# A change to a kernel

A Trainium2 kernel in Tile for eight cores. Each change is traced through the code before it is run; then its result is given, and at the end why.

## The inputs

From the reference program:

~~~python
D_MODEL = 1024
BATCH = 1
SEQ = 1024
DEPTH = 1
HEAD_DIM = 64
NSA_HEADS = 8
NSA_KV_HEADS = 2
NSA_GROUP = NSA_HEADS // NSA_KV_HEADS
CMP_BLOCK = 32
CMP_STRIDE = 16
CMP_HIDDEN = 256
SLC_BLOCK = 64
N_SELECT = 16
WINDOW = 512
NSA_Q_BLOCK = 64
N_BRANCH = 3
CONV_CHANNELS = 256
CONV_WIDTH = 31
GLA_HEADS = 4
GLA_KEY_DIM = 128
GLA_VALUE_DIM = 256
GLA_GATE_RANK = 16
GLA_TAU = 16.0
GLA_CHUNK = 64
REL_BUCKETS = 32
REL_MAX_DIST = 128
D_FF = -(-8 * D_MODEL // (3 * 256)) * 256
PLE_DIM = 256
EPS = 1e-6
NEG = -1e30
BIG = 1e30
D_MIX = NSA_HEADS * HEAD_DIM + CONV_CHANNELS + GLA_VALUE_DIM
IN_SPLITS = (
    NSA_HEADS * HEAD_DIM,
    NSA_KV_HEADS * HEAD_DIM, NSA_KV_HEADS * HEAD_DIM,
    NSA_KV_HEADS * HEAD_DIM, NSA_KV_HEADS * HEAD_DIM,
    NSA_KV_HEADS * HEAD_DIM, NSA_KV_HEADS * HEAD_DIM,
    NSA_HEADS * N_BRANCH,
    2 * CONV_CHANNELS,
    GLA_KEY_DIM, GLA_KEY_DIM, GLA_VALUE_DIM,
    GLA_GATE_RANK,
    GLA_VALUE_DIM,
)
D_IN = sum(IN_SPLITS)
~~~

The reference program's inputs, by name, type and shape, before any split over the cores:

~~~text
x: bfloat16 [1, 1024, 1024]
p: bfloat16 [1, 1, 1024, 256]
rel_bias: bfloat16 [32, 8]
mix_norm_g: bfloat16 [1, 1024]
w_in: bfloat16 [1, 1024, 2600]
w_out: bfloat16 [1, 1024, 1024]
cmp_pos_k: bfloat16 [1, 32, 64]
cmp_w1_k: bfloat16 [1, 2048, 256]
cmp_b1_k: bfloat16 [1, 256]
cmp_w2_k: bfloat16 [1, 256, 64]
cmp_pos_v: bfloat16 [1, 32, 64]
cmp_w1_v: bfloat16 [1, 2048, 256]
cmp_b1_v: bfloat16 [1, 256]
cmp_w2_v: bfloat16 [1, 256, 64]
conv_w: bfloat16 [1, 31, 256]
conv_b: bfloat16 [1, 256]
conv_ln_g: bfloat16 [1, 256]
conv_ln_b: bfloat16 [1, 256]
gla_w_alpha: bfloat16 [1, 16, 128]
gla_b_alpha: bfloat16 [1, 128]
gla_norm_g: bfloat16 [1, 256]
ffn_norm_g: bfloat16 [1, 1024]
ffn_w_gate: bfloat16 [1, 1024, 2816]
ffn_w_up: bfloat16 [1, 1024, 2816]
ffn_w_down: bfloat16 [1, 2816, 1024]
ple_norm_g: bfloat16 [1, 1024]
ple_w_gate: bfloat16 [1, 1024, 1024]
ple_w_proj: bfloat16 [1, 256, 1024]
final_norm_g: bfloat16 [1024]
~~~

## The kernel

This version passes the check below. Parts that the changes do not touch are left out, as marked.

~~~python
import math
import numpy as np
import ml_dtypes
import concourse.bass as bass
import concourse.tile as tile
from concourse import mybir
BF = mybir.dt.bfloat16
F32 = mybir.dt.float32
ACT = mybir.ActivationFunctionType
OP = mybir.AluOpType
AX = mybir.AxisListType
ALL8 = ("core_a", "core_b", "hbm")
GROUPS = [list(range(8))]
EPS = 1e-6
NEG = -1e30
# ... lines 16 to 33 left out
def _consts():
    bf = ml_dtypes.bfloat16
    i = np.arange(128)
    ident = (i[:, None] == i[None, :]).astype(np.float32)
    j128 = (i[:, None] + i[None, :] == 127).astype(np.float32)
    j63 = (i[:, None] + i[None, :] == 62).astype(np.float32)
    wk = np.where(i[None, :] >= i[:, None], NEG, 0.0)
# ... lines 41 to 43 left out
    cb = np.concatenate([ident, j128, j63, wk, wq, tri], axis=1).astype(bf)
    lo = (same & (i[:, None] > i[None, :])).astype(np.float32)
    cf = np.concatenate([tri / 16.0, lo / 16.0], axis=1).astype(np.float32)
    d = np.arange(2048) - 1023
    b = _bucket(d)
    oh = np.zeros((33, 2048), np.float32)
# ... lines 50 to 58 left out
def kernel(tc, ins, outs):
    nc = tc.nc
    V, S, P, T, Y = nc.vector, nc.scalar, nc.gpsimd, nc.tensor, nc.sync
    cb_np, cf_np, oh_np, ind_np = _consts()
    cb_d = nc.inline_tensor(cb_np, name="c_bf")
    cf_d = nc.inline_tensor(cf_np, name="c_f32")
    oh_d = nc.inline_tensor(oh_np, name="c_oh")
    ind_d = nc.inline_tensor(ind_np, name="c_ind")
    w3 = ins["w_in"][0].rearrange("(k p) c -> p k c", p=128)
    out = outs[0]
    vtab = nc.dram_tensor("vtab", [2048], BF)
    es = ExitStack()
    es.enter_context(tc.manual_schedule())
    main = es.enter_context(tc.tile_pool(name="main", bufs=1))
    wk = es.enter_context(tc.tile_pool(name="wk", bufs=2))
    wts = es.enter_context(tc.tile_pool(name="wts", bufs=1))
    psn = [tc.tile_pool(name="psA", bufs=8, space=bass.MemoryType.PSUM)]
    psp = [psn[0].__enter__()]
    def next_psum(name, last=False):
        psn[0].__exit__(None, None, None)
        psn[0] = tc.tile_pool(name=name, bufs=8, space=bass.MemoryType.PSUM, reuse_waits="tile")
        psp[0] = es.enter_context(psn[0]) if last else psn[0].__enter__()
# ... lines 81 to 91 stand in the diff
        t = wts.tile(shape, BF, tag="w", bufs=NW, name=name)
        Y.dma_start(out=t[:], in_=src)
        return t
    def colsrc(nm, c0, n):
        return ins[nm][0].rearrange("(k p) c -> p k c", p=128)[:, :, c0:c0 + n]
# ... lines 97 to 103 stand in the diff
            mm(pw[:], zw[:, 0:128], zw[:], True, True, True)
    xown = main.tile([128, 1024], BF, name="xown")
    Y.dma_start(out=xown[:], in_=ins["x"][0])
    vecA = main.tile([128, 128], BF, name="vecA")
    V.memset(vecA[:], 0.0)
    S.dma_start(out=vecA[0:8, :], in_=ins["mix_norm_g"][0].rearrange("(a b) -> a b", b=128))
    cb = main.tile([128, 768], BF, name="cb")
# ... lines 111 to 127 stand in the diff
    V.memset(rel[:], 1.0)
# ... lines 129 to 142 stand in the diff
        V.tensor_scalar(t[:], sumsq, scale, EPS, OP.mult, OP.add)
        r = wk.tile([128, w], F32, tag="rr%d" % w, bufs=4, name="rr")
        P.tensor_tensor(r[:], t[:], mhalf[:, 0:w], OP.pow)
        return r
    KV = at_.tile([128, 2, 8, 128], BF, name="KV")
    QK = at_.tile([128, 3, 8, 128], BF, name="QK")
    Vsw = at_.tile([128, 8, 134], BF, name="Vsw")
    HR = at_.tile([64, 8, 64], BF, name="HR")
    GA = at_.tile([128, 8, 65], F32, name="GA")
# ... lines 152 to 164 stand in the diff
    col = col_cm.__enter__()
    sems = list(col.sems)
    def xch(k, o, i, acquire, **kw):
        inc = col.remote_dma_broadcast_einops(o, i, remote_sem=sems[k], **kw)
        col.wait_inc(sems[k], inc, acquire=[acquire])
# ... lines 170 to 176 stand in the diff
    P.dma_start(out=vecs[32:64, 64:128], in_=ins["cmp_pos_v"][0])
    P.dma_start(out=vecs[0:1, 0:32], in_=ins["cmp_b1_k"][0:1, :])
    P.dma_start(out=vecs[0:1, 32:64], in_=ins["cmp_b1_v"][0:1, :])
# ... lines 180 to 189 stand in the diff
        for k in range(8):
            o = pa_[:, k * 128:(k + 1) * 128] if k < 5 else pb_[:, (k - 5) * 128:(k - 4) * 128]
            T.transpose(o, h[:, k * 128:(k + 1) * 128], ident)
        o = wk.tile([128, 8, 128], BF, tag="hT", bufs=2, name=name)
        V.tensor_tensor(o[:, 0:5, :], pa_[:, 0:640].rearrange("p (a b) -> p a b", a=5),
                        gcols[:, 0:5].unsqueeze(2).to_broadcast([128, 5, 128]), OP.mult)
        for k in range(5, 8):
            S.activation(o[:, k, :], pb_[:, (k - 5) * 128:(k - 4) * 128], ACT.Copy, scale=gcols[:, k:k + 1])
        return o
    warm(13)
    pt = sbank(BF, name="pt_vecA")
    T.transpose(pt[:, 0:128], vecA[:], ident)
# ... lines 202 to 211 stand in the diff
    DG = [wts.tile([128, 31, 128], BF, tag="w", bufs=NW, name="DG%d" % c) for c in range(2)]
    cols = main.tile([128, 128], F32, name="cols")
    posT = main.tile([128, 32], BF, name="posT")
    def build_dg(a, b, eng):
        for t in range(a, b):
            c = cols[:, 64 + (t % 31) * 2 + t // 31:65 + (t % 31) * 2 + t // 31]
            if eng is S:
                S.activation(DG[t // 31][:, t % 31, :], ident, ACT.Copy, scale=c)
            else:
                eng.tensor_scalar(DG[t // 31][:, t % 31, :], ident, c, None, OP.mult)
    skv = at_.tile([128, 2, 128], BF, name="skv")
    sv = at_.tile([128, 8, 134], BF, name="sv")
# ... lines 224 to 302 stand in the diff
            dst, src = sqk[:, 4 * t + o:4 * t + o + 3:2, 0, :], p3[o * 64:o * 64 + 64]
            if t == 0:
                V.tensor_scalar(dst, src, 0.125, None, OP.mult)
# ... lines 306 to 332 stand in the diff
    pown = main.tile([128, 256], BF, name="pown")
    wpp = [None]
    def ldp():
        wpp[0] = wload(ins["ple_w_proj"][0].rearrange("(k p) c -> p k c", p=128), [128, 2, 1024], "wpp")
    fg, fu, fd, wpg = [None] * 6, [None] * 6, [None] * 6, [None] * 2
    def ldg(c, ld=wload):
        n = 512 if c < 5 else 256
        fg[c] = ld(colsrc("ffn_w_gate", c * 512, n), [128, 8, n], "fg%d" % c)
    def ldu(c, ld=wload):
        n = 512 if c < 5 else 256
        fu[c] = ld(colsrc("ffn_w_up", c * 512, n), [128, 8, n], "fu%d" % c)
# ... lines 344 to 384 stand in the diff
    gkt = at_.tile([128, 128], F32, name="gkt")
    eb = at_.tile([128, 128], F32, name="eb")
    enb = at_.tile([128, 128], F32, name="enb")
# ... lines 388 to 392 left out
    def gla1b():
        pfm = bank(name="pfm")
        proj(pfm[:, 0:128], C3, 0)
        proj(pfm[:, 128:256], C3, 128)
        S.copy(gqk[:], pfm[:, 0:256])
    def gla1c():
        ptk = bank(name="ptk")
        for k in range(8):
            mm(ptk[:, 0:384], xT[:, k, :], C3[:, k, 128:512], k == 0, k == 7)
# ... lines 402 to 405 left out
    def gla1d():
# ... lines 407 to 415 left out
    def gla1e():
        pU = bank(name="pU")
        mm(pU[:], kd[:], gvz[:].rearrange("p a b -> p (a b)"), True, True)
        for h in range(4):
            r = slice(h * 32, h * 32 + 32)
            S.copy(U01[r, :, :], pU[:].rearrange("p (c f) -> p c f", c=2)[r, :, h * 64:h * 64 + 64])
        P.tensor_scalar(sg_[:, 0:64], U0, eb[:, 127:128], None, OP.mult)
        P.tensor_tensor(sg_[:, 0:64], sg_[:, 0:64], U01[:, 1, :], OP.add)
        P.tensor_tensor(sg_[:, 64:65], eb[:, 63:64], eb[:, 127:128], OP.mult)
        xch(4, GA[:], sg_[:], GA[:], repeat="R p f -> S p R f")
        P.tensor_scalar(qt[:], gqk[:, 0:128], 32.0 ** -0.5, None, OP.mult)
        P.tensor_tensor(qt[:], qt[:], eb[:], OP.mult)
        P.tensor_tensor(kt[:], gqk[:, 128:256], enb[:], OP.mult)
        for h in range(4):
            P.tensor_copy(qtz[h * 32:h * 32 + 32, h, :], qt[h * 32:h * 32 + 32, :])
    grg = main.tile([128, 256], F32, name="grg")
    def gla_gate():
        pgr = bank(name="pgr")
        for k in range(8):
            mm(pgr[:, 0:256], xT[:, k, :], C4[:, k, 16:272], k == 0, k == 7)
        e = wk.tile([128, 256], F32, tag="ge", name="ge")
# ... lines 437 to 443 stand in the diff
    def gla_scan():
        P.memset(Sx[:, 0, :], 0.0)
        for n in range(7):
            P.tensor_scalar(Sx[:, n + 1, :], Sx[:, n, :], GA[:, n, 64:65], None, OP.mult)
            P.tensor_tensor(Sx[:, n + 1, :], Sx[:, n + 1, :], GA[:, n, 0:64], OP.add)
        S0 = at_.tile([128, 2, 64], F32, name="S0")
        P.tensor_copy(S0[:, 0, :], Sx[:, bass.ds(pidp, 1), :].rearrange("p o f -> p (o f)"))
        P.tensor_scalar(S0[:, 1, :], S0[:, 0, :], eb[:, 63:64], None, OP.mult)
        P.tensor_tensor(S0[:, 1, :], S0[:, 1, :], U0, OP.add)
        for h in range(4):
            r = slice(h * 32, h * 32 + 32)
            P.tensor_copy(Sz[r, :, h * 64:h * 64 + 64], S0[r, :, :])
    aT = at_.tile([128, 4, 128], BF, name="aT")
    def gla2a():
        pa = bank(name="pa")
        mm(pa[:], kt[:], qtz[:].rearrange("p a b -> p (a b)"), True, True)
        V.tensor_tensor(aT[:], pa[:].rearrange("p (a b) -> p a b", a=4), TRI.unsqueeze(1).to_broadcast([128, 4, 128]), OP.mult)
    def gla2b():
        po = bank(name="pogla")
# ... lines 463 to 472 left out
    def gla2c():
# ... lines 474 to 480 left out
    def conv1():
        pc = bank(name="pconv")
# ... lines 483 to 485 left out
        S.activation(e[:], pc[:, 256:512], ACT.Tanh, scale=0.5)
        V.scalar_tensor_tensor(hT[:, :, 32:160], e[:].rearrange("p (a b) -> p a b", a=2), 1.0,
                               pc[:, 0:256].rearrange("p (a b) -> p a b", a=2), OP.add, OP.mult)
        xch(5, HH[:, 1:9], hT[:, :, 128:160], HH[:, 1:9], repeat="R p h t -> S p R h t")
        gate_on(hT[0:1, 1, 128:160])
# ... lines 491 to 496 left out
    def halo():
        P.tensor_copy(hT[:, :, 0:32], HH[:, bass.ds(pidp, 1), :, :].rearrange("p o h t -> p (o h) t"))
    cy = main.tile([128, 256], F32, name="cy")
    def conv2(h2):
        pcv = bank(name="pcv")
# ... lines 502 to 508 stand in the diff
        ldg(2)
        bst = main.tile([128, 6], F32, name="bst")
        V.bn_stats(bst[:], cy[:])
        mv = main.tile([128, 2], F32, name="mv")
        V.bn_aggr(mv[:], bst[:])
        cr = rstd_of(mv[:, 1:2], 1, 1.0)
        G["cv"] = (cy, mv, cr)
# ... lines 516 to 523 stand in the diff
        e2 = wk.tile([128, 256], F32, tag="ge", name="ge2")
        S.activation(e2[:], cy[:], ACT.Tanh)
        P.tensor_scalar(e2[:], e2[:], 1.0, None, OP.add)
        P.tensor_tensor(ycv, e2[:], cy[:], OP.mult)
    gate = Vsw[:, :, 130:133]
    sn = main.tile([128, 8, 64], BF, name="sn")
    Q = [QK[:, b, :, :].rearrange("p a b -> p (a b)") for b in range(3)]
    qa, KA = Q[0], (None, Q[1], Q[2])
    def cmp_kv():
        pk = bank(name="pkc")
        for r in range(8):
            mm(pk[0:64, 0:63], W2[:, r, 0, :], HR[:, r, 0:63], r == 0, r == 7)
        for r in range(8):
            mm(pk[0:63, 64:128], HR[:, r, 0:63], W2[:, r, 1, :], r == 0, r == 7)
        V.tensor_copy(kca[0:64, 0:63], pk[0:64, 0:63])
        S.copy(Vc[0:63, 0:64], pk[0:63, 64:128])
    def cmp_max():
        pc = bank(name="pc1")
        for i in range(8):
# ... lines 543 to 591 stand in the diff
            add = None
            if br == 0:
                add = (J63, HC[:, i * 128:(i + 1) * 128])
                mm(o, kca[:], qi, True, False, True)
            else:
                if j == i:
                    add = (J128, HT[:, 0:128])
                elif j == i - 1:
                    add = (J128, HT[:, 128:256])
                elif br == 2 and j == i - 4:
                    add = (ident, WK)
                mm(o, KA[br][:, j * 128:(j + 1) * 128], qi, True, add is None, True)
# ... lines 604 to 618 stand in the diff
        V.tensor_scalar(dn[:], pair[:, :, :, 64:65].rearrange("p a b c -> p a (b c)"), 1e-30, None, OP.max)
        V.reciprocal(dn[:], dn[:])
        V.tensor_tensor(dn[:], dn[:], gate[:, i0:i0 + 2, :], OP.mult)
        t0 = at_.tile([128, 2, 3, 64], F32, tag="t0", bufs=2, name="t0")
        V.tensor_tensor(t0[:], pair[:, :, :, 0:64], dn[:].unsqueeze(3).to_broadcast([128, 2, 3, 64]), OP.mult)
        t1 = at_.tile([128, 2, 64], F32, tag="t1", bufs=2, name="t1")
        E = V if i0 == 0 else P
        E.tensor_tensor(t1[:], t0[:, :, 0, :], t0[:, :, 1, :], OP.add)
        E.tensor_tensor(sn[:, i0:i0 + 2, :], t1[:], t0[:, :, 2, :], OP.add)
    def ple_proj():
        ptp = sbank(BF, n=1024, name="ptp")
        for k in range(2):
            T.transpose(ptp[:, k * 128:(k + 1) * 128], pown[:, k * 128:(k + 1) * 128], ident)
        pT_ = wk.tile([128, 256], BF, tag="pT_", bufs=1, name="pT_")
        V.tensor_copy(pT_[:], ptp[:, 0:256])
        for c in range(2):
            pb2 = sbank(name="ppp")
            for k in range(2):
                mm(pb2[:], pT_[:, k * 128:(k + 1) * 128], wpp[0][:, k, c * 512:(c + 1) * 512], k == 0, k == 1)
# ... lines 638 to 698 stand in the diff
    late = es.enter_context(tc.tile_pool(name="late", bufs=1, reuse_waits="tile"))
    def lload(src, shape, name):
        t = late.tile(shape, BF, tag="l", bufs=NL, name=name)
        Y.dma_start(out=t[:], in_=src)
        return t
    gate_on(RN[0:1, 7, :])
# ... lines 705 to 712 left out
    ldg(5)
    ldu(5)
    ldd(5)
# ... lines 716 to 722 stand in the diff
    V.tensor_copy(yT[:, 4:8, :], ptz[:, 0:512].rearrange("p (a b) -> p a b", a=4))
    ple_proj()
    px = [sbank(name="px%d" % c) for c in range(2)]
    for c in range(2):
        for k in range(4, 8):
            mm(px[c][:], yT[:, k, :], wo[c][:, k, :], k == 4, False)
    warm(4)
    pty = sbank(BF, n=1024, name="pty2")
    RNf = RN[:].rearrange("p a b -> p (a b)")
    for k in range(4):
        T.transpose(pty[:, k * 128:(k + 1) * 128], RNf[:, k * 128:(k + 1) * 128], ident)
    V.tensor_copy(yT[:, 0:4, :], pty[:, 0:512].rearrange("p (a b) -> p a b", a=4))
    x1 = wk.tile([128, 1024], F32, tag="xf", bufs=3, name="x1")
    junk2 = wk.tile([128, 1024], BF, tag="junk", bufs=1, name="junk2")
    def sumsq(x, c, ss):
        sl = slice(c * 512, c * 512 + 512)
# ... lines 739 to 747 left out
    for c in range(2):
        sl = slice(c * 512, c * 512 + 512)
# ... lines 750 to 785 left out
    x2 = wk.tile([128, 1024], F32, tag="xf", bufs=3, name="x2")
    x2b = wk.tile([128, 1024], BF, tag="hn", bufs=2, name="x2b")
    for c in range(2):
        sl = slice(c * 512, c * 512 + 512)
        V.tensor_tensor(x2[:, sl], pd[c][:], x1[:, sl], OP.add)
        S.copy(x2b[:, sl], x2[:, sl])
    warm(6)
    x2T = transp(x2b, cols[:, 16:24], "x2T")
# ... lines 794 to 796 left out
    r2h = main.tile([128, 1], F32, name="r2h")
    V.tensor_scalar(r2h[:], r2[:], 0.5, None, OP.mult)
    pgt = [sbank(name="pgt%d" % c) for c in range(2)]
    th = wk.tile([128, 1024], F32, tag="xf", bufs=3, name="th")
    x3 = wk.tile([128, 1024], F32, tag="xf", bufs=3, name="x3")
    x3g = main.tile([128, 1024], F32, name="x3g")
    for c in range(2):
        sl = slice(c * 512, c * 512 + 512)
        for k in range(8):
            mm(pgt[c][:], x2T[:, k, :], wpg[c][:, k, :], k == 0, k == 7)
        S.activation(th[:, sl], pgt[c][:], ACT.Tanh, scale=r2h[:])
# ... lines 808 to 814 stand in the diff
    for c in range(2):
        sl = slice(c * 512, c * 512 + 512)
        if c == 0:
            V.tensor_scalar(fin[:, sl], x3g[:, sl], r3[:], None, OP.mult)
        else:
            S.activation(fin[:, sl], x3g[:, sl], ACT.Copy, scale=r3[:])
        inc = col.remote_dma_broadcast_einops(evr[c][:], fin[:, sl], remote_sem=sems[c], repeat="R p f -> S p R f")
        col.wait_inc(sems[c], inc, acquire=[evr[c][:]])
    for c in range(2):
        Y.dma_start(out=ov[:, :, c * 512:c * 512 + 512], in_=evr[c][:])
    es.close()
~~~

## The check

Each version is built for the chip and then run in the instruction-level simulator with its race detector on. The run must end, and the outputs must be finite and agree with the reference within bounds. A version can fail by a data race, a semaphore race, a deadlock, NaN or inf, wrong values, a read of memory that it has not written, or a refusal by the build. The simulator fills memory that was never written with NaN and refuses most reads of bytes that still belong to an earlier tile. Tile gives a tile its slot at its first write; tiles of one tag take their slots in the order in which the code first writes them, while other ready work may be reordered; a deadlock over slots is found when the kernel is built. The race detector takes semaphore waits and drains, with what follows from them, as order. Queue order serves between TensorE's matmuls and transposes, except in the row-tile case below; on another engine it does not order a compute instruction's write after an earlier compute instruction's read, whatever the distance. It also counts as data races, when nothing orders them, two engines on one PSUM bank and 32-partition quadrant, reads included; two matmuls from different row tiles of one tiling mode into one bank and quadrant; and two Pool instructions in which different Q7 cores both read or both write the same 16 partitions, the cores being counted from each operand's start partition. A wait on an engine's compute instruction covers its earlier compute instructions. Most reads of SBUF or PSUM bytes last written under another tensor's name are refused, padding included.

## Change 1, to the kernel above

~~~diff
--- before.py
+++ after.py
@@ -81,11 +81,12 @@
     at_cm = tc.tile_pool(name="attn", bufs=1)
     at_ = at_cm.__enter__()
     def bank(dt=F32, n=512, name=None, tag="bk"):
-        return psp[0].tile([128, n], dt, tag=tag, bufs=2 if tag == "p2" else 1, name=name or "pst")
+        return psp[0].tile([128, n], dt, tag=tag, bufs=2, name=name or "pst")
     def sbank(dt=F32, n=512, name=None):
         return psp[0].tile([128, n], dt, tag="b", bufs=8, name=name or "pst")
     def big(name):
-        return psp[0].tile([128, 1024], F32, tag="bb", bufs=2, name=name)
+        return psp[0].tile([128, 1024], F32, tag="bb", bufs=nbig[0], name=name)
+    nbig = [3]
     def mm(o, l, r, st, sp, skip=False):
         T.matmul(o, l, r, start=st, stop=sp, skip_group_check=skip)
     def wload(src, shape, name):
@@ -97,7 +98,6 @@
     zw = main.tile([128, 512], BF, name="zw")
     V.memset(zw[:], 0.0)
     ow = main.tile([128, 512], BF, name="ow")
-    V.memset(ow[:], 1.0)
     def warm(n):
         pw = sbank(name="pw")
         for _ in range(n):
@@ -111,17 +111,16 @@
     Y.dma_start(out=cb[:], in_=cb_d[:, :])
     ident, J128, J63 = cb[:, 0:128], cb[:, 128:256], cb[:, 256:384]
     WK, WQ, TRI = cb[:, 384:512], cb[:, 512:640], cb[:, 640:768]
-    ident = cb[:, 0:128]
     def bcast(eng, nm, n, src):
         t = main.tile([128, n], BF, name="bc_" + nm)
         eng.dma_start(out=t[:], in_=src.to_broadcast([128, n]))
         return t
     sqk = wts.tile([64, 8, 3, 128], BF, tag="w", bufs=NW, name="sqk")
-    C0 = wload(w3[:, :, 512:896], [128, 8, 384], "C0")
-    C1 = wload(w3[:, :, 896:1304], [128, 8, 408], "C1")
-    C2 = wload(w3[:, :, 0:512], [128, 8, 512], "C2")
+    CB = wload(w3[:, :, 768:1152], [128, 8, 384], "CB")
+    CQ = wload(w3[:, :, 0:512], [128, 8, 512], "CQ")
+    CV = wload(w3[:, :, 512:768], [128, 8, 256], "CV")
+    CW = wload(w3[:, :, 1152:1304], [128, 8, 152], "CW")
     wga = main.tile([128, 8, 16], BF, name="wga")
-    S.dma_start(out=wga[:], in_=w3[:, :, 2328:2344])
     vecs = main.tile([128, 128], BF, name="vecs")
     V.memset(vecs[:], 0.0)
     rel = main.tile([33, 1], BF, name="rel")
@@ -129,14 +128,15 @@
     P.dma_start(out=rel[0:32, :], in_=ins["rel_bias"][:, :])
     oh = wk.tile([33, 2048], BF, tag="xf", bufs=3, name="oh")
     P.dma_start(out=oh[:], in_=oh_d[:, :])
-    P.dma_start(out=vecs[64:126, :], in_=ins["conv_w"][0].rearrange("l (h c) -> (l h) c", h=2))
-    scr = nc.dram_tensor("scr", [8, 64], BF)
+    S.dma_start(out=vecs[64:126, :], in_=ins["conv_w"][0].rearrange("l (h c) -> (l h) c", h=2))
+    scr = nc.dram_tensor("scr", [16, 64], BF)
     gates_n = [0]
     def gate_on(ap):
         Y.dma_start(out=scr[gates_n[0]:gates_n[0] + 1, 0:ap.shape[-1]], in_=ap)
         gates_n[0] += 1
     mhalf = main.tile([128, 8], F32, name="mhalf")
     V.memset(mhalf[:], -0.5)
+    V.memset(ow[:], 1.0)
     pidp = P.partition_id()
     def rstd_of(sumsq, n, scale, w=1):
         t = wk.tile([128, w], F32, tag="rs%d" % w, bufs=4, name="rs")
@@ -152,13 +152,26 @@
     HH = at_.tile([128, 9, 2, 32], BF, name="HH")
     RN = main.tile([128, 8, 64], BF, name="RN")
     Z = at_.tile([128, 8, 128], BF, name="Z")
-    Zc = at_.tile([128, 3, 128], BF, name="Zc")
+    Zc = at_.tile([128, 8, 128], BF, name="Zc")
     Vc = at_.tile([128, 65], BF, name="Vc")
     gvz = at_.tile([128, 2, 256], BF, name="gvz")
     qtz = at_.tile([128, 4, 128], BF, name="qtz")
     Sz = at_.tile([128, 2, 256], BF, name="Sz")
     kca = at_.tile([128, 128], BF, name="kca")
-    V.memset(HH[:, 0, :, :], 0.0)
+    HC = at_.tile([128, 1024], BF, name="HC")
+    HT = at_.tile([128, 256], BF, name="HT")
+    def flat2(t):
+        s = t.shape
+        if len(s) == 3:
+            t = t.rearrange("p a b -> p (a b)")
+        return t.rearrange("p (a b) -> p a b", b=512)
+    def fillv(dst, src, eng=None):
+        d = flat2(dst)
+        src = src.unsqueeze(1).to_broadcast([dst.shape[0], d.shape[1], 512])
+        if eng is S:
+            S.activation(d, src, ACT.Copy)
+        else:
+            V.tensor_copy(d, src)
     col_cm = tc.collective(
         replica_groups=GROUPS, sems=7,
         shared_outs=[KV[:], QK[0:64], Vsw[:], HR[:], GA[:], HH[:, 1:9], RN[:]])
@@ -170,7 +183,10 @@
     hn = wk.tile([128, 1024], BF, tag="hn", bufs=2, name="hn")
     junk = wk.tile([128, 1024], BF, tag="junk", bufs=1, name="junk")
     ss = wk.tile([128, 1], F32, tag="ss", bufs=4, name="ss")
+    fillv(QK[64:128, 0], zw[64:128, :], S)
+    fillv(QK[64:128, 1], zw[64:128, :], S)
     S.activation(junk[:], xown[:], ACT.Square, accum_out=ss[:])
+    S.dma_start(out=wga[:], in_=w3[:, :, 2328:2344])
     r0 = rstd_of(ss[:], 1, 1.0 / 1024)
     V.tensor_scalar(hn[:], xown[:], r0[:], None, OP.mult)
     P.dma_start(out=vecs[32:64, 0:64], in_=ins["cmp_pos_k"][0])
@@ -180,10 +196,7 @@
     P.dma_start(out=vecs[8:16, :], in_=ins["ffn_norm_g"][0].rearrange("(a b) -> a b", b=128))
     P.dma_start(out=vecs[16:24, :], in_=ins["ple_norm_g"][0].rearrange("(a b) -> a b", b=128))
     WB = at_.tile([128, 32, 64], BF, name="WB")
-    V.memset(WB[0:64, :, 32:64], 0.0)
-    V.memset(WB[64:128, :, 0:32], 0.0)
-    P.dma_start(out=WB[0:64, :, 0:32], in_=ins["cmp_w1_k"][0].rearrange("(l d) h -> d l h", d=64))
-    P.dma_start(out=WB[64:128, :, 32:64], in_=ins["cmp_w1_v"][0].rearrange("(l d) h -> d l h", d=64))
+    fillv(QK[64:128, 2], zw[64:128, :])
     def transp(h, gcols, name):
         pa_ = sbank(BF, n=1024, name="pta_" + name)
         pb_ = sbank(BF, n=1024, name="ptb_" + name)
@@ -202,10 +215,19 @@
     colA = main.tile([128, 8], F32, name="colA")
     V.tensor_copy(colA[:], pt[:, 0:8])
     xT = transp(hn, colA[:], "xT")
-    warm(2)
-    V.tensor_copy(kca[:], zw[:, 0:128])
-    V.memset(kca[96:97, 0:63], 1.0)
-    V.tensor_copy(Zc[:].rearrange("p a b -> p (a b)"), zw[:, 0:384])
+    vrow = wk.tile([1, 2048], BF, tag="xf", bufs=3, name="vrow")
+    pvb = [sbank(name="pv%d" % c) for c in range(4)]
+    for c in range(4):
+        mm(pvb[c][0:1, :], rel[:], oh[:, c * 512:c * 512 + 512], True, True)
+    for c in range(4):
+        if c % 2 == 0:
+            S.copy(vrow[:, c * 512:(c + 1) * 512], pvb[c][0:1, :])
+        else:
+            V.tensor_copy(vrow[:, c * 512:(c + 1) * 512], pvb[c][0:1, :])
+    vt = vtab[:]
+    S.dma_start(out=vtab[:].rearrange("(a b) -> a b", a=1), in_=vrow[:])
+    Y.dma_start(out=HT[:], in_=bass.AP(tensor=vt.tensor, offset=896, ap=[[1, 128], [1, 256]]))
+    Y.dma_start(out=HC[0:63, :], in_=bass.AP(tensor=vt.tensor, offset=0, ap=[[16, 63], [1, 1024]]))
     C3 = wts.tile([128, 8, 512], BF, tag="w", bufs=NW, name="C3")
     C4 = wts.tile([128, 8, 272], BF, tag="w", bufs=NW, name="C4")
     C5 = wts.tile([128, 8, 512], BF, tag="w", bufs=NW, name="C5")
@@ -224,79 +246,15 @@
     def proj(o, w, c0):
         for k in range(8):
             mm(o, w[:, k, c0:c0 + o.shape[0]], xT[:, k, :], k == 0, k == 7)
-    pk = [sbank(name="pkv%d" % t) for t in range(2)]
-    for t in range(2):
-        proj(pk[t][:, 0:128], C0, t * 128)
-    V.tensor_copy(skv[0:64, 0, :], pk[0][0:64, 0:128])
-    S.copy(skv[64:128, 0, :], pk[1][0:64, 0:128])
-    V.tensor_copy(skv[0:64, 1, :], pk[0][64:128, 0:128])
-    S.copy(skv[64:128, 1, :], pk[1][64:128, 0:128])
-    xch(0, KV[:], skv[:], KV[:], repeat="R p g t -> S p g R t")
-    warm(4)
-    vrow = wk.tile([1, 2048], BF, tag="xf", bufs=3, name="vrow")
-    for c in range(4):
-        pv = sbank(name="pv")
-        mm(pv[0:1, :], rel[:], oh[:, c * 512:c * 512 + 512], True, True)
-        if c % 2 == 0:
-            S.copy(vrow[:, c * 512:(c + 1) * 512], pv[0:1, :])
-        else:
-            V.tensor_copy(vrow[:, c * 512:(c + 1) * 512], pv[0:1, :])
-    S.dma_start(out=vtab[:].rearrange("(a b) -> a b", a=1), in_=vrow[:])
-    HT = at_.tile([128, 256], BF, name="HT")
-    HC = at_.tile([128, 1024], BF, name="HC")
-    vt = vtab[:]
-    V.tensor_copy(HC[:].rearrange("p (a b) -> p a b", a=2), zw[:].unsqueeze(1).to_broadcast([128, 2, 512]))
-    Y.dma_start(out=HT[:], in_=bass.AP(tensor=vt.tensor, offset=896, ap=[[1, 128], [1, 256]]))
-    Y.dma_start(out=HC[0:63, :], in_=bass.AP(tensor=vt.tensor, offset=0, ap=[[16, 63], [1, 1024]]))
-    cf = main.tile([128, 256], F32, name="cf")
-    P.dma_start(out=cf[:], in_=cf_d[:, :])
-    walpha = main.tile([16, 128], BF, name="walpha")
-    P.dma_start(out=walpha[:], in_=ins["gla_w_alpha"][0])
-    balpha = bcast(P, "balpha", 128, ins["gla_b_alpha"][0:1, :])
-    zb = zw[64:128, :].unsqueeze(1)
-    for b in range(3):
-        S.activation(QK[64:128, b, :, :].rearrange("p a b -> p (a b)").rearrange("p (a b) -> p a b", a=2),
-                     zb.to_broadcast([64, 2, 512]), ACT.Copy)
     pks, pkw = sbank(name="pks"), sbank(name="pkw")
-    proj(pks[:, 0:128], C0, 256)
-    proj(pkw[:, 0:128], C1, 128)
-    V.memset(sv[:, :, 64:65], 1.0)
-    V.memset(sv[:, :, 129:130], 1.0)
-    V.memset(sv[:, :, 133:134], 0.0)
+    proj(pks[:, 0:128], CB, 0)
+    proj(pkw[:, 0:128], CB, 256)
+    pq = [sbank(name="pq%d" % t) for t in range(2)]
+    for b in range(4):
+        proj(pq[b // 2][:, (b % 2) * 128:(b % 2) * 128 + 128], CQ, b * 128)
     for g in range(2):
         V.tensor_copy(sqk[:, g * 4:g * 4 + 4, 1, :], pks[g * 64:g * 64 + 64, 0:128].unsqueeze(1).to_broadcast([64, 4, 128]))
         S.copy(sqk[:, g * 4:g * 4 + 4, 2, :], pkw[g * 64:g * 64 + 64, 0:128].unsqueeze(1).to_broadcast([64, 4, 128]))
-    pvs, pvw = sbank(name="pvs"), sbank(name="pvw")
-    for k in range(8):
-        mm(pvs[:, 0:128], xT[:, k, :], C1[:, k, 0:128], k == 0, k == 7)
-    for k in range(8):
-        mm(pvw[:, 0:152], xT[:, k, :], C1[:, k, 256:408], k == 0, k == 7)
-    pga = sbank(name="pga")
-    gaT = main.tile([16, 128], BF, name="gaT")
-    proj(pga[0:16, 0:128], wga, 0)
-    eg = wk.tile([128, 24], F32, tag="eg", name="eg")
-    S.activation(eg[:], pvw[:, 128:152], ACT.Tanh, scale=0.5)
-    for g in range(2):
-        V.tensor_copy(sv[:, g * 4:g * 4 + 4, 0:64], pvs[:, g * 64:g * 64 + 64].unsqueeze(1).to_broadcast([128, 4, 64]))
-        S.copy(sv[:, g * 4:g * 4 + 4, 65:129], pvw[:, g * 64:g * 64 + 64].unsqueeze(1).to_broadcast([128, 4, 64]))
-    V.tensor_copy(gaT[:], pga[0:16, 0:128])
-    V.tensor_scalar(sv[:, :, 130:133], eg[:].rearrange("p (a b) -> p a b", a=8), 0.5, 0.5, OP.mult, OP.add)
-    pt = sbank(BF, name="pt_vec")
-    T.transpose(pt[:, 0:128], vecs[:], ident)
-    V.tensor_copy(cols[:], pt[:, 0:128])
-    V.tensor_copy(posT[:], cols[:, 32:64])
-    V.tensor_scalar(cols[:, 64:126], cols[:, 64:126], 0.5, None, OP.mult)
-    pla = sbank(name="pla")
-    mm(pla[:, 0:128], gaT[:], walpha[:], True, True)
-    xa = at_.tile([128, 128], F32, name="xa")
-    ab = at_.tile([128, 128], F32, name="ab")
-    la = at_.tile([128, 128], F32, name="la")
-    V.tensor_tensor(xa[:], pla[:, 0:128], balpha[:], OP.add)
-    V.scalar_tensor_tensor(ab[:], xa[:], -1.0, xa[:], OP.mult, OP.min)
-    build_dg(0, 8, V)
-    pq = [sbank(name="pq%d" % t) for t in range(2)]
-    for b in range(4):
-        proj(pq[b // 2][:, (b % 2) * 128:(b % 2) * 128 + 128], C2, b * 128)
     for t in range(2):
         p3 = pq[t][:, 0:256].rearrange("p (a b) -> p a b", a=2)
         for o in range(2):
@@ -306,27 +264,68 @@
             else:
                 S.activation(dst, src, ACT.Copy, scale=0.125)
     xch(1, QK[0:64], sqk[:], QK[0:64], rearrange="R p S b t -> S p b R t")
+    pk = [sbank(name="pkv%d" % t) for t in range(2)]
+    for t in range(2):
+        proj(pk[t][:, 0:128], CV, t * 128)
+    V.tensor_copy(skv[0:64, 0, :], pk[0][0:64, 0:128])
+    S.copy(skv[64:128, 0, :], pk[1][0:64, 0:128])
+    V.tensor_copy(skv[0:64, 1, :], pk[0][64:128, 0:128])
+    S.copy(skv[64:128, 1, :], pk[1][64:128, 0:128])
+    xch(0, KV[:], skv[:], KV[:], repeat="R p g t -> S p g R t")
+    gate_on(sqk[0:1, 7, 0, 0:64])
+    Y.dma_start(out=C3[:], in_=w3[:, :, 1816:2328])
+    P.dma_start(out=WB[0:64, :, 0:32], in_=ins["cmp_w1_k"][0].rearrange("(l d) h -> d l h", d=64))
+    P.dma_start(out=WB[64:128, :, 32:64], in_=ins["cmp_w1_v"][0].rearrange("(l d) h -> d l h", d=64))
+    pvs, pvw = sbank(name="pvs"), sbank(name="pvw")
+    for k in range(8):
+        mm(pvs[:, 0:128], xT[:, k, :], CB[:, k, 128:256], k == 0, k == 7)
+    for k in range(8):
+        mm(pvw[:, 0:152], xT[:, k, :], CW[:, k, 0:152], k == 0, k == 7)
+    pga = sbank(name="pga")
+    gaT = main.tile([16, 128], BF, name="gaT")
+    proj(pga[0:16, 0:128], wga, 0)
+    V.memset(sv[:, :, 64:65], 1.0)
+    V.memset(sv[:, :, 129:130], 1.0)
+    V.memset(sv[:, :, 133:134], 0.0)
+    eg = wk.tile([128, 24], F32, tag="eg", name="eg")
+    S.activation(eg[:], pvw[:, 128:152], ACT.Tanh, scale=0.5)
+    for g in range(2):
+        V.tensor_copy(sv[:, g * 4:g * 4 + 4, 0:64], pvs[:, g * 64:g * 64 + 64].unsqueeze(1).to_broadcast([128, 4, 64]))
+        S.copy(sv[:, g * 4:g * 4 + 4, 65:129], pvw[:, g * 64:g * 64 + 64].unsqueeze(1).to_broadcast([128, 4, 64]))
+    V.tensor_scalar(sv[:, :, 130:133], eg[:].rearrange("p (a b) -> p a b", a=8), 0.5, 0.5, OP.mult, OP.add)
     xch(2, Vsw[:], sv[:], Vsw[:], rearrange="R p S f -> S p R f")
-    S.activation(ab[:], ab[:], ACT.Exp)
-    S.activation(ab[:], ab[:], ACT.Ln, bias=1.0)
-    V.scalar_tensor_tensor(la[:], xa[:], 0.0, ab[:], OP.min, OP.subtract)
-    def fill(dst, src):
-        V.tensor_copy(dst.rearrange("p a b -> p (a b)").rearrange("p (a b) -> p a b", a=2),
-                      src.unsqueeze(1).to_broadcast([dst.shape[0], 2, 512]))
-    fill(QK[64:65, 1, :, :], ow[64:65, :])
-    fill(QK[64:66, 2, :, :], ow[64:66, :])
-    fill(QK[64:65, 2, :, :], zw[64:65, :])
-    V.tensor_copy(Z[:].rearrange("p a b -> p (a b)").rearrange("p (a b) -> p a b", a=2), zw[:].unsqueeze(1).to_broadcast([128, 2, 512]))
+    pt = sbank(BF, name="pt_vec")
+    T.transpose(pt[:, 0:128], vecs[:], ident)
+    warm(8)
+    V.tensor_copy(cols[:], pt[:, 0:128])
+    V.tensor_scalar(cols[:, 64:126], cols[:, 64:126], 0.5, None, OP.mult)
+    fillv(Z[:], zw[:])
+    fillv(QK[64:65, 1], ow[64:65, :])
+    fillv(QK[64:66, 2], ow[64:66, :])
+    fillv(QK[64:65, 2], zw[64:65, :])
+    V.tensor_copy(posT[:], cols[:, 32:64])
+    V.tensor_copy(gaT[:], pga[0:16, 0:128])
+    fillv(WB[0:64, :, 32:64].rearrange("p a b -> p (a b)") if False else HC[64:128], zw[64:128, :])
+    for h_ in range(2):
+        V.tensor_copy(WB[h_ * 64:h_ * 64 + 64, :, 32 - h_ * 32:64 - h_ * 32], zw[h_ * 64:h_ * 64 + 64, 0:32].unsqueeze(1).to_broadcast([64, 32, 32]))
+    V.tensor_copy(HC[32:64, 0:1], zw[32:64, 0:1]) if False else None
+    fillv(Zc[:], zw[:])
+    V.tensor_copy(kca[:], zw[:, 0:128])
+    V.memset(kca[96:97, 0:63], 1.0)
     V.memset(Vc[:], 0.0)
     V.memset(Vc[0:63, 64:65], 1.0)
+    cf = main.tile([128, 256], F32, name="cf")
+    P.dma_start(out=cf[:], in_=cf_d[:, :])
+    walpha = main.tile([16, 128], BF, name="walpha")
+    P.dma_start(out=walpha[:], in_=ins["gla_w_alpha"][0])
+    balpha = bcast(P, "balpha", 128, ins["gla_b_alpha"][0:1, :])
     W2 = at_.tile([64, 8, 2, 64], BF, name="W2")
-    V.memset(W2[0:32, :, 1, :], 0.0)
-    V.memset(W2[32:64, :, 0, :], 0.0)
     P.dma_start(out=W2[0:32, :, 0, :], in_=ins["cmp_w2_k"][0].rearrange("(r j) d -> j r d", j=32))
     P.dma_start(out=W2[32:64, :, 1, :], in_=ins["cmp_w2_v"][0].rearrange("(r j) d -> j r d", j=32))
-    gate_on(sqk[0:1, 7, 0, 0:64])
-    Y.dma_start(out=C3[:], in_=w3[:, :, 1816:2328])
-    Y.dma_start(out=C4[:], in_=w3[:, :, 2328:2600])
+    for h_ in range(2):
+        V.tensor_copy(W2[h_ * 32:h_ * 32 + 32, :, 1 - h_, :], zw[h_ * 32:h_ * 32 + 32, :].rearrange("p (a b) -> p a b", a=8))
+    for t in (gvz, qtz, Sz):
+        S.activation(t[:].rearrange("p a b -> p (a b)"), zw[:], ACT.Copy)
     wo = [None, None]
     def ldo(c):
         wo[c] = wload(colsrc("w_out", c * 512, 512), [128, 8, 512], "wout%d" % c)
@@ -344,41 +343,52 @@
     def ldd(c, ld=wload):
         n = 4 if c < 5 else 2
         fd[c] = ld(ins["ffn_w_down"][0].rearrange("(k p) c -> p k c", p=128)[:, c * 4:c * 4 + n, :], [128, n, 1024], "fd%d" % c)
-    pb = sbank(name="pbias")
-    for l in range(32):
-        mm(pb[0:64, 0:1], WB[:, l, :], posT[:, l:l + 1], l == 0, l == 31)
+    Y.dma_start(out=C4[:], in_=w3[:, :, 2328:2600])
+    Y.dma_start(out=C5[:], in_=w3[:, :, 1304:1816])
+    next_psum("psB")
+    xa = at_.tile([128, 128], F32, name="xa")
+    ab = at_.tile([128, 128], F32, name="ab")
+    la = at_.tile([128, 128], F32, name="la")
+    def decay():
+        pla = bank(name="pla")
+        mm(pla[:, 0:128], gaT[:], walpha[:], True, True)
+        V.tensor_tensor(xa[:], pla[:, 0:128], balpha[:], OP.add)
+        V.scalar_tensor_tensor(ab[:], xa[:], -1.0, xa[:], OP.mult, OP.min)
+        S.activation(ab[:], ab[:], ACT.Exp)
+        S.activation(ab[:], ab[:], ACT.Ln, bias=1.0)
+        V.scalar_tensor_tensor(la[:], xa[:], 0.0, ab[:], OP.min, OP.subtract)
     hb = main.tile([64, 1], F32, name="hb")
-    V.tensor_tensor(hb[:], pb[0:64, 0:1], cols[0:64, 0:1], OP.add)
     shd = at_.tile([64, 8, 64], BF, name="shd")
     V.memset(shd[:, :, 63:64], 0.0)
     KVf = KV[:].rearrange("p g a b -> p g (a b)")
-    ph = sbank(name="phid")
-    phv = ph[0:64, 0:126].rearrange("p (g n) -> p g n", g=2)
-    for l in range(32):
-        mm(phv, WB[:, l, :], KVf[:, :, l:l + 993:16], l == 0, l == 31)
-    hx = wk.tile([64, 2, 63], F32, tag="hx", name="hx")
-    V.tensor_scalar(hx[:], phv, hb[:], 0.5, OP.add, OP.mult)
-    he = wk.tile([64, 2, 63], F32, tag="he", name="he")
-    S.activation(he[:], hx[:], ACT.Tanh)
-    for g in range(2):
-        V.scalar_tensor_tensor(shd[:, g * 4:g * 4 + 4, 0:63], he[:, g, :].unsqueeze(1).to_broadcast([64, 4, 63]), 1.0,
-                               hx[:, g, :].unsqueeze(1).to_broadcast([64, 4, 63]), OP.add, OP.mult)
-    xch(3, HR[:], shd[:], HR[:], rearrange="R p S f -> S p R f")
-    build_dg(31, 46, S)
-    build_dg(16, 31, P)
-    glag = bcast(P, "glag", 256, ins["gla_norm_g"][0:1, :])
-    lng = bcast(P, "lng", 256, ins["conv_ln_g"][0:1, :])
-    lnb = bcast(P, "lnb", 256, ins["conv_ln_b"][0:1, :])
-    cvb = bcast(P, "cvb", 256, ins["conv_b"][0:1, :])
-    P.dma_start(out=pown[:], in_=ins["p"][0, 0])
-    fing = bcast(P, "fing", 1024, ins["final_norm_g"].rearrange("(a b) -> a b", a=1))
-    gate_on(shd[0:1, 7, :])
-    Y.dma_start(out=C5[:], in_=w3[:, :, 1304:1816])
-    ldo(0)
-    ldo(1)
-    for t in (gvz, qtz, Sz):
-        S.activation(t[:].rearrange("p a b -> p (a b)"), zw[:], ACT.Copy)
-    next_psum("psB")
+    def hidden1():
+        pb = bank(name="pbias")
+        for l in range(32):
+            mm(pb[0:64, 0:1], WB[:, l, :], posT[:, l:l + 1], l == 0, l == 31)
+        V.tensor_tensor(hb[:], pb[0:64, 0:1], cols[0:64, 0:1], OP.add)
+    def hidden2():
+        ph = bank(name="phid")
+        phv = ph[0:64, 0:126].rearrange("p (g n) -> p g n", g=2)
+        for l in range(32):
+            mm(phv, WB[:, l, :], KVf[:, :, l:l + 993:16], l == 0, l == 31)
+        hx = wk.tile([64, 2, 63], F32, tag="hx", name="hx")
+        V.tensor_scalar(hx[:], phv, hb[:], 0.5, OP.add, OP.mult)
+        he = wk.tile([64, 2, 63], F32, tag="he", name="he")
+        S.activation(he[:], hx[:], ACT.Tanh)
+        for g in range(2):
+            V.scalar_tensor_tensor(shd[:, g * 4:g * 4 + 4, 0:63], he[:, g, :].unsqueeze(1).to_broadcast([64, 4, 63]), 1.0,
+                                   hx[:, g, :].unsqueeze(1).to_broadcast([64, 4, 63]), OP.add, OP.mult)
+        xch(3, HR[:], shd[:], HR[:], rearrange="R p S f -> S p R f")
+        gate_on(shd[0:1, 7, :])
+        ldo(0)
+        ldo(1)
+    def consts():
+        G["glag"] = bcast(P, "glag", 256, ins["gla_norm_g"][0:1, :])
+        G["lng"] = bcast(P, "lng", 256, ins["conv_ln_g"][0:1, :])
+        G["lnb"] = bcast(P, "lnb", 256, ins["conv_ln_b"][0:1, :])
+        G["cvb"] = bcast(P, "cvb", 256, ins["conv_b"][0:1, :])
+        P.dma_start(out=pown[:], in_=ins["p"][0, 0])
+        G["fing"] = bcast(P, "fing", 1024, ins["final_norm_g"].rearrange("(a b) -> a b", a=1))
     G = {}
     gqk = at_.tile([128, 256], F32, name="gqk")
     gv = at_.tile([128, 256], BF, name="gv")
@@ -437,7 +447,7 @@
         S.activation(e[:], pgr[:, 0:256], ACT.Tanh, scale=0.5)
         V.scalar_tensor_tensor(e[:], e[:], 1.0, pgr[:, 0:256], OP.add, OP.mult)
         P.tensor_scalar(e[:], e[:], 0.5, None, OP.mult)
-        P.tensor_tensor(grg[:], e[:], glag[:], OP.mult)
+        P.tensor_tensor(grg[:], e[:], G["glag"][:], OP.mult)
     ysm = main.tile([128, 512], BF, name="ysm")
     ycv, ygl = ysm[:, 0:256], ysm[:, 256:512]
     Sx = at_.tile([128, 8, 64], F32, name="Sx")
@@ -502,7 +512,7 @@
         sl = slice(h2 * 128, h2 * 128 + 128)
         for l in range(31):
             mm(pcv[:, 0:128], hT[:, h2, 2 + l:130 + l], DG[h2][:, l, :], l == 0, l == 30)
-        V.tensor_tensor(cy[:, sl], pcv[:, 0:128], cvb[:, sl], OP.add)
+        V.tensor_tensor(cy[:, sl], pcv[:, 0:128], G["cvb"][:, sl], OP.add)
         if h2 == 0:
             return
         ldd(1)
@@ -516,8 +526,8 @@
     def conv3():
         cy, mv, cr = G["cv"]
         P.tensor_scalar(cy[:], cy[:], mv[:, 0:1], cr[:], OP.subtract, OP.mult)
-        P.tensor_tensor(cy[:], cy[:], lng[:], OP.mult)
-        P.tensor_tensor(cy[:], cy[:], lnb[:], OP.add)
+        P.tensor_tensor(cy[:], cy[:], G["lng"][:], OP.mult)
+        P.tensor_tensor(cy[:], cy[:], G["lnb"][:], OP.add)
         P.tensor_scalar(cy[:], cy[:], 0.5, None, OP.mult)
     def conv4():
         cy, mv, cr = G["cv"]
@@ -543,49 +553,77 @@
             o = pc[:, i * 64:i * 64 + 63]
             mm(o, qa[:, i * 128:(i + 1) * 128], kca[:, 0:63], True, False, True)
             mm(o, HC[:, i * 128:(i + 1) * 128], J63[:, 0:63], False, True, True)
-        pcv_ = pc[:].rearrange("p (a b) -> p a b", a=8)
-        V.tensor_reduce(Zc[:, :, 96:97], pcv_[:, 5:8, 0:63], AX.X, OP.max, negate=True)
-        V.tensor_reduce(Z[:, 0:5, 96:97], pcv_[:, 0:5, 0:63], AX.X, OP.max, negate=True)
-        V.tensor_scalar(Z[:, 0, 96:97], Z[:, 0, 96:97], 1e20, None, OP.min)
+        V.tensor_reduce(Zc[:, :, 96:97], pc[:].rearrange("p (a b) -> p a b", a=8)[:, :, 0:63], AX.X, OP.max, negate=True)
+        V.tensor_scalar(Zc[:, 0, 96:97], Zc[:, 0, 96:97], 1e20, None, OP.min)
     def cmp_row():
-        pz = bank(name="pzc")
-        for a in range(3):
-            mm(pz[:, a * 128:a * 128 + 128], Zc[:, a, :], ident, True, True, True)
-        V.tensor_copy(qa[96:97, 640:1024], pz[96:97, 0:384])
-    def pass1(i, br):
+        for a in range(2):
+            pz = bank(name="pzc")
+            for t in range(4):
+                mm(pz[:, t * 128:t * 128 + 128], Zc[:, a * 4 + t, :], ident, True, True, True)
+            if a == 0:
+                V.tensor_copy(qa[96:97, 0:512], pz[96:97, 0:512])
+            else:
+                S.copy(qa[96:97, 512:1024], pz[96:97, 0:512])
+    def pass1(i, brs):
         qi = qa[:, i * 128:(i + 1) * 128]
-        ka = KA[br]
-        j0 = 0 if br == 1 else max(0, i - 4)
-        n = (i + 1 - j0) * 128
         pq = big("pq")
-        for b0 in range(0, n, 512):
-            b1 = min(n, b0 + 512)
-            adds = []
-            for j in range(j0, i + 1):
-                o = (j - j0) * 128
-                if b0 <= o < b1:
-                    if j == i:
-                        adds.append((o, HT[:, 0:128], J128))
-                    elif j == i - 1:
-                        adds.append((o, HT[:, 128:256], J128))
-                    elif br == 2 and j == i - 4:
-                        adds.append((o, ident, WQ))
-            mm(pq[:, b0:b1], qi, ka[:, j0 * 128 + b0:j0 * 128 + b1], True, not adds, True)
-            for t, (o, l, r) in enumerate(adds):
-                mm(pq[:, o:o + 128], l, r, False, t == len(adds) - 1, True)
-        V.tensor_reduce(Z[:, i, 63 + br:64 + br], pq[:, 0:n], AX.X, OP.max, negate=True)
+        for base, br in zip((0, 512), brs):
+            ka = KA[br]
+            j0 = 0 if br == 1 else max(0, i - 4)
+            n = (i + 1 - j0) * 128
+            for b0 in range(0, n, 512):
+                b1 = min(n, b0 + 512)
+                adds = []
+                for j in range(j0, i + 1):
+                    o = (j - j0) * 128
+                    if b0 <= o < b1:
+                        if j == i:
+                            adds.append((o, HT[:, 0:128], J128))
+                        elif j == i - 1:
+                            adds.append((o, HT[:, 128:256], J128))
+                        elif br == 2 and j == i - 4:
+                            adds.append((o, ident, WQ))
+                mm(pq[:, base + b0:base + b1], qi, ka[:, j0 * 128 + b0:j0 * 128 + b1], True, not adds, True)
+                for t, (o, l, r) in enumerate(adds):
+                    mm(pq[:, base + o:base + o + 128], l, r, False, t == len(adds) - 1, True)
+        if len(brs) == 2:
+            V.tensor_reduce(Z[:, i, 64:66], pq[:].rearrange("p (a b) -> p a b", a=2)[:, :, 0:n], AX.X, OP.max, negate=True)
+        else:
+            V.tensor_reduce(Z[:, i, 63 + br:64 + br], pq[:, 0:n], AX.X, OP.max, negate=True)
+    def maxrow(i0):
+        pz = bank(name="pz")
+        for t in range(4):
+            mm(pz[:, t * 128:(t + 1) * 128], Z[:, i0 + t, :], ident, True, True, True)
+        V.tensor_copy(qa[64:66, i0 * 128:i0 * 128 + 512], pz[64:66, 0:512])
+    groups = [(i, (br,)) for i in (7, 6, 5, 4) for br in (1, 2)] + [(i, (1, 2)) for i in (3, 2, 1, 0)]
+    fills1 = {
+        0: [decay, lambda: build_dg(0, 8, S)],
+        1: [hidden1, lambda: build_dg(8, 14, S)],
+        2: [hidden2],
+        3: [gla1b],
+        4: [gla1c, consts],
+        5: [gla1d],
+        6: [gla_gate],
+        7: [conv1, gla1e],
+        8: [lambda: maxrow(4), lambda: build_dg(14, 31, S)],
+        9: [cmp_kv, lambda: build_dg(31, 62, P)],
+        10: [cmp_max],
+        11: [cmp_row, lambda: maxrow(0)],
+    }
+    for n, (i, brs) in enumerate(groups):
+        pass1(i, brs)
+        for f in fills1.get(n, []):
+            f()
+    next_psum("psC")
+    nbig[0] = 2
     opair = [None]
-    def maxrow(i):
-        pz = bank(name="pz")
-        mm(pz[:, 0:128], Z[:, i, :], ident, True, True)
-        hi = 66 if i > 4 else 97
-        V.tensor_copy(qa[64:hi, i * 128:(i + 1) * 128], pz[64:hi, 0:128])
-    def blocks(i):
-        bl = [(i, 1, j) for j in range(i + 1)] + [(i, 2, j) for j in range(max(0, i - 4), i + 1)]
-        return bl + [(i, 0, 0)] if i <= 4 else bl
-    def chunk(bl, ex, c):
-        part = bl[c * 4:c * 4 + 4]
-        pT = bank(name="pT", tag="p2")
+    blk = []
+    for i in range(7, -1, -1):
+        blk += [(i, 1, j) for j in range(i + 1)] + [(i, 2, j) for j in range(max(0, i - 4), i + 1)] + [(i, 0, 0)]
+    exs = {}
+    def chunk(c):
+        part = blk[c * 8:c * 8 + 8]
+        pT = big("pT")
         for t, (i, br, j) in enumerate(part):
             qi = qa[:, i * 128:(i + 1) * 128]
             o = pT[:, t * 128:(t + 1) * 128]
@@ -604,15 +642,20 @@
             if add:
                 mm(o, add[0], add[1], False, True, True)
         n = len(part) * 128
-        S.activation(ex[:, c * 512:c * 512 + n], pT[:, 0:n], ACT.Exp)
-    def pvc(bl, ex, ts):
-        for t in ts:
-            if t >= len(bl):
-                continue
-            i, br, j = bl[t]
+        ex = at_.tile([128, 1024], BF, tag="ex", bufs=3, name="ex")
+        S.activation(ex[:, 0:n], pT[:, 0:n], ACT.Exp)
+        exs[c] = ex
+    def pvc(c):
+        ex = exs[c]
+        for t, (i, br, j) in enumerate(blk[c * 8:c * 8 + 8]):
+            if i % 2 == 1 and br == 1 and j == 0:
+                opair[0] = bank(name="po", tag="po")
+                mm(opair[0][:, 0:390], ident, zw[:, 0:390], True, False, True)
             po = opair[0][:, (i % 2) * 195:(i % 2) * 195 + 195]
             rhs = Vc[:] if br == 0 else Vsw[:, j, (br - 1) * 65:br * 65]
             mm(po[:, br * 65:br * 65 + 65], ex[:, t * 128:(t + 1) * 128], rhs, False, br == 0, True)
+            if br == 0 and i % 2 == 0:
+                combine(i)
     def combine(i0):
         pair = opair[0][:, 0:390].rearrange("p (a b c) -> p a b c", a=2, b=3)
         dn = wk.tile([128, 2, 3], F32, tag="dn", name="dn")
@@ -638,61 +681,17 @@
             S.activation(pph[:, c * 512:(c + 1) * 512], pb2[:], ACT.Copy, scale=0.5)
     pph = main.tile([128, 1024], BF, name="pph")
     yT = main.tile([128, 8, 128], BF, name="yT")
-    def keep(n=1):
-        for _ in range(n):
-            mm(opair[0][:, 0:390], zw[:, 0:128], zw[:, 0:390], False, False, True)
-    def keep(n=1):
-        kp = bank(name="kp")
-        for _ in range(n):
-            mm(kp[:], zw[:, 0:128], zw[:], True, True, True)
-    fills = {
-        (7, 0): [gla1b, lambda: build_dg(8, 12, V)], (7, 1): [gla1c, lambda: build_dg(12, 16, V)], (7, 2): [gla1d, lambda: build_dg(46, 50, V)], (7, 3): [cmp_kv],
-        (6, 0): [cmp_max, gla1e], (6, 1): [cmp_row, conv1, lambda: build_dg(50, 54, V)], (6, 2): [lambda: build_dg(54, 62, V)],
-        (5, 0): [gla_gate], (5, 1): [gla2a], (5, 2): [halo, gla_scan],
-        (4, 0): [lambda: conv2(0)], (4, 1): [lambda: conv2(1)],
-        (3, 0): [conv3],
-        (2, 0): [conv4, gla2b], (1, 0): [gla2c],
+    fills2 = {
+        0: [halo], 1: [gla2a], 2: [gla_scan], 3: [lambda: conv2(0)], 5: [lambda: conv2(1)], 6: [gla2b], 7: [conv3], 8: [gla2c], 9: [conv4],
     }
-    def p1(n):
-        if 0 <= n < 16:
-            pass1(7 - n // 2, 1 + n % 2)
-    for n in range(4):
-        p1(n)
-        if n == 2:
-            maxrow(7)
-    maxrow(6)
-    cmpl = [(7, 0, 0), (6, 0, 0), (5, 0, 0)]
-    exc = at_.tile([128, 384], BF, name="exc")
-    for i in range(7, -1, -1):
-        bl = blocks(i)
-        ex = at_.tile([128, 13 * 128], BF, tag="ex", bufs=2, name="ex")
-        nch = (len(bl) + 3) // 4
-        if i == 5:
-            chunk(cmpl, exc, 0)
-            pvc(cmpl, exc, (0, 1))
-            combine(6)
-        for c in range(max(nch, 2)):
-            if c < nch:
-                chunk(bl, ex, c)
-            if c < 2:
-                p1((7 - i) * 2 + 4 + c)
-            for f in fills.get((i, c), []):
-                f()
-            keep(2)
-            if c == 0 and i % 2 == 1:
-                opair[0] = bank(name="po", tag="po")
-                mm(opair[0][:, 0:390], ident, zw[:, 0:390], True, False, True)
-            if 0 < c <= nch:
-                pvc(bl, ex, range(c * 4 - 4, c * 4))
-        keep(1)
-        if i > 1:
-            maxrow(i - 2)
-        if max(nch, 2) == nch:
-            pvc(bl, ex, range(nch * 4 - 4, len(bl)))
-        if i == 5:
-            pvc(cmpl, exc, (2,))
-        if i % 2 == 0 and i < 6:
-            combine(i)
+    nch = (len(blk) + 7) // 8
+    for c in range(nch + 1):
+        if c < nch:
+            chunk(c)
+        for f in fills2.get(c, []):
+            f()
+        if c > 0:
+            pvc(c - 1)
     xch(6, RN[:], sn[:], RN[:], rearrange="R p S f -> S p R f")
     col_cm.__exit__(None, None, None)
     at_cm.__exit__(None, None, None)
@@ -716,7 +715,7 @@
     for c in range(2):
         wpg[c] = wload(colsrc("ple_w_gate", c * 512, 512), [128, 8, 512], "wpg%d" % c)
     evr = [wts.tile([128, 8, 512], BF, tag="w", bufs=NW, name="evr%d" % c) for c in range(2)]
-    next_psum("psC", True)
+    next_psum("psD", True)
     ptz = sbank(BF, n=1024, name="ptz")
     for k in range(4):
         T.transpose(ptz[:, k * 128:(k + 1) * 128], ysm[:, k * 128:(k + 1) * 128], ident)
@@ -808,7 +807,7 @@
         V.scalar_tensor_tensor(th[:, sl], th[:, sl], 1.0, pph[:, sl], OP.add, OP.mult)
         V.tensor_tensor(x3[:, sl], th[:, sl], x2[:, sl], OP.add)
         sumsq(x3, c, ssx[:, 4:6])
-        V.tensor_tensor(x3g[:, sl], x3[:, sl], fing[:, sl], OP.mult)
+        V.tensor_tensor(x3g[:, sl], x3[:, sl], G["fing"][:, sl], OP.mult)
     r3 = rstd2(ssx[:, 4:6])
     fin = wk.tile([128, 1024], BF, tag="hn", bufs=2, name="fin")
     ov = out[0].rearrange("(r p) f -> p r f", r=8)
~~~

### Trace

1. Hunks in order.
- `bank` now gives `bufs=2` to every tag. `big` takes `nbig[0]`, 3 at first. The `ow` memset moves.
- Weights become CB, CQ, CV, CW: one more tile of tag "w". The `wga` load moves, conv_w goes to the S queue, `scr` has 16 rows.
- `Zc` grows to 8. `HC` and `HT` are created early. `V.memset(HH[:, 0, :, :], 0.0)` goes. `fillv` appears.
- QK rows 64:128 are filled earlier; the WB zeroing and loads move.
- The bias table is made right after xT; the full zero fill of `HC` goes.
- Exchange 1 precedes exchange 0. Fills are regrouped, and `HC[64:128]` gets one.
- Decay, hidden layer and consts become functions run in `psB`.
- Pass 1 becomes 12 groups, then pool `psC` runs chunks of 8 blocks.
- `fing` and others are read through `G`; the last pool is `psD`.

2. Do the PSUM pools fit? In `psB`, "bk" holds 2 banks and "bb" 3 tiles of 4 KiB, so 2 + 6 = 8 banks. In `psC`, `nbig[0] = 2` gives 4 banks, "bk" 2, "po" 2: again 8. Each fits exactly.

3. Does `fillv` form legal patterns? For `QK[64:128, 0]` the shape is [64, 8, 128], flattened to [64, 1024], then [64, 2, 512]; the source becomes [64, 2, 512]. `HC[64:128]` is 2-D and gives the same. For `QK[64:66, 2]` source and destination both start at partition 64. Operands are SBUF bf16 on V or S. The order ones on 64:66, then zeros on 64:65, leaves row 64 zero and row 65 one for branch 2, as wanted.

4. The zeroing of WB: `h_ = 0` covers rows 0:64, columns 32:64; `h_ = 1` covers rows 64:128, columns 0:32. The DMAs write the complements, so all of WB is written before `hidden1`. W2 likewise: rows 0:32 plane 1, rows 32:64 plane 0, the rest by DMA.

5. Slots of tag "w": NW stands in no printed line. First writes run sqk, CB, CQ, CV, CW, C3, C4, C5, DG0 (group 0), wout0 and wout1 (group 2), the six loads in `conv1` (group 7), DG1 (group 9). The readers of sqk and of CB to CW all come before `psB`, so tiles that need their slots later wait on work already issued. No cycle shows, though the total cannot be formed.

6. Projection columns. CB starts at column 768: `proj(pks, CB, 0)` reads 768:896, old C0 offset 256. `pkw` at 256 reads 1024:1152, old C1 offset 128. `pvs` takes CB 128:256 = 896:1024, old C1 offset 0. CW 0:152 = 1152:1304, old C1 256:408. CV 0:256 = 512:768. All agree.

7. Pass 1. Group 0 is i = 7, branch 1: n = 1024, two 512 pieces. Group 3 is i = 6, branch 2: j0 = 2, n = 640. Group 8 is i = 3 with both branches: n = 512, bases 0 and 512, ending at 1024. Group 11 is i = 0: n = 128 in each bank. `Z[:, i, 64:66]` takes two maxima. `maxrow(4)` after group 8 finds rows 4 to 7 reduced by groups 0 to 7; groups 9 to 11 use i below 4. `maxrow(0)` follows group 11. Order holds.

8. `cmp_max` in group 10 uses query rows 64:66 already filled for i of 4 and up; `kca` rows 64:66 are zero from its copy, so finite values drop out. But the second matmul, `mm(o, HC[:, i * 128:(i + 1) * 128], J63[:, 0:63], False, True, True)`, reads all 128 partitions of `HC`. Who writes each? The DMA `Y.dma_start(out=HC[0:63, :], ...)` has `[16, 63]`: rows 0 to 62. `fillv(... if False else HC[64:128], zw[64:128, :])` writes rows 64 to 127. Row 63 remains. The only line that could touch it, `V.tensor_copy(HC[32:64, 0:1], zw[32:64, 0:1]) if False else None`, never executes, and would cover one column only.

9. Does J63 hide row 63? It has a one where i + j = 62; row 63 would need j = -1, so its weights are all zero. The simulator's fill there is NaN, and NaN times 0 is NaN in the sum over 128 partitions. The earlier code wrote `zw` into the whole tile before the DMA; that line is removed. `HC` lies in the pool `attn`, opened before any SBUF pool closes, so no other write supplies those bytes. The left-out lines were unchanged by the diff. The first matmul of `cmp_max` reads never-written bytes on every core and every schedule.

10. Second place: `HH[:, 0]`. The memset is gone and no added line writes it; the exchange delivers `HH[:, 1:9]`. `halo` copies `HH[:, bass.ds(pidp, 1), :, :]` into `hT[:, :, 0:32]`. On core 0 the index is 0, so it reads unwritten bytes. On cores 1 to 7 the index is in the written range. This comes in `psC`, later than step 8.

11. Names read through `G`: `consts` runs in group 4, `gla_gate` in group 6, `conv2` and `fing` later, and `G = {}` precedes the loop. `la` is made in group 0 and `gla1d` stands in group 5. No gap.

12. Second pass: 36 + 30 + 8 = 74 blocks, 10 chunks, the last with 2. Chunk 0 is (7, 1, 0) to (7, 1, 7); `pvc(0)` opens `po` at j = 0. Chunk 9 holds blocks 72 and 73, (0, 2, 0) and (0, 0, 0); `pvc(9)` at c = 10 ends with `combine(0)`. `exs[c]` is set one trip ahead, with 3 buffers of `ex`. The group is opened by one start over 390 columns, later matmuls add without start, so bits in that bank stay set, as the Trainium skill's PSUM page requires of groups sharing a bank.

13. Exchange 1 before 0 keeps a semaphore each, `sems[1]` and `sems[0]`, and acquires on their own tiles; no wait is shared.

14. Weighing: no build or slot fault shows. Two reads of unwritten memory do: `HC` row 63 in `cmp_max`, certain on all cores and met first, and `HH[:, 0]` in `halo` on core 0. The cause is a read of never-written memory; its NaN fill could also be what gets reported. The forecast is failure by the read of `HC` row 63.

Verdict before the run: it reads memory that it has not written, or goes out of bounds (chance of passing: 4 in 100).

### Result

The version read memory that it had not written, or went out of bounds.

~~~text
concourse.bass_interp.WorkerFailure: Worker process crashed during simulation: 1 (exit code 1), 2 (exit code 1)
Worker 1 raised RuntimeError: Attempt to read data for sbuf tensor HC_158 (id: 35) accessed memory that's partially uninitialized
(The other workers' errors are in this exception's `raised`, and on stderr.)
~~~

## Trying a fix

Steps 8 and 9 found it: the refused tensor `HC_158` is `HC`, whose row 63 lies between the DMA's rows 0:63 and the fill of 64:128. A zero fill of 32:64 must precede the DMA. Step 10's `HH[:, 0]` also gets its memset back.

~~~diff
--- before.py
+++ after.py
@@ -159,4 +159,5 @@
     Sz = at_.tile([128, 2, 256], BF, name="Sz")
     kca = at_.tile([128, 128], BF, name="kca")
+    V.memset(HH[:, 0, :, :], 0.0)
     HC = at_.tile([128, 1024], BF, name="HC")
     HT = at_.tile([128, 256], BF, name="HT")
@@ -198,4 +199,5 @@
     WB = at_.tile([128, 32, 64], BF, name="WB")
     fillv(QK[64:128, 2], zw[64:128, :])
+    fillv(HC[32:64], zw[32:64, :])
     def transp(h, gcols, name):
         pa_ = sbank(BF, n=1024, name="pta_" + name)
~~~

Rows 32 to 63 of `HC` become zero before the DMA rewrites 32 to 62, so row 63 stays zero, and Tile orders the two overlapping writes. Core 0 reads zeros from `HH[:, 0]`. No tile or slot is added. The risk is a fault that the early stop hid, in the second pass or in the left-out lines, such as a race or wrong values; nothing printed shows one, so passing is likelier than not. Chance of passing: 77 in 100.

The patched version passed the check.

The run confirms that no unwritten byte is read once `HC[32:64]` is zeroed ahead of the DMA and `HH[:, 0]` has its memset; the patched version was not run on a chip. This cures the fault and keeps the rest of change 1, at the price of two small VectorE writes. Neither hunk was tested alone, so the run does not prove that each was needed. The copy to `HC[32:64, 0:1]` behind `if False` stays as dead code.

## Why change 1 failed

The rule is the check's own: memory never written may as a rule not be read by a plain matmul or a copy, even where its weight is zero. Before change 1, a `zw` copy over the whole of `HC`, ahead of the DMA, supplied row 63, and a memset supplied `HH[:, 0]`.

On a chip (not run), row 63 of `J63` is all zero, so finite leftovers would add nothing, while leftover NaN or inf bits would spoil the sums.

The trace in hindsight. The forecast of the trace was right, by the real cause; steps 8 and 9 decided it by listing the writers of `HC` and the zero row of `J63`.

Step 5 is false: "First writes run sqk, CB, CQ, CV, CW, C3". `wload` writes CB, CQ, CV and CW first; `sqk` is only allocated before them and is first written by the `pks` copies, so it comes fifth, before C3.

Step 5 also left the slot total open, since `NW` is not printed; the patched version passed with the same tiles, which settles that doubt. Step 11 rested on a guess that the left-out `gla1d` reads `la`. Step 14's doubt over how the fault is reported is settled as a refused read.

Step 9 slips in its last sentence: the first matmul of `cmp_max` reads only `qa` and `kca`; the read of `HC` is the second, as step 8 says.

Step 10's fault on `HH[:, 0]` does not show in the message printed. The patched version restores the memset, so no run shows that fault by itself.

To carry over. When a change removes a zero fill or replaces it by partial fills, add up the bytes each remaining writer covers against those every instruction reads, counting matmul rows whose weights are zero.
